# A change to a kernel

A Trainium2 kernel in raw Bass. Each change is traced through the code before it is run; then its result is given, and at the end why.

## The inputs

From the reference program:

~~~python
D_MODEL = 2048
BATCH = 1
SEQ = 256
DEPTH = 2
N_MIXERS = 2
N_HEADS = 16
HEAD_DIM = D_MODEL // N_HEADS
DSA_KV_HEADS = 4
DSA_GROUP = N_HEADS // DSA_KV_HEADS
IDX_HEADS = 16
IDX_DIM = 128
TOPK_MAX = 256
Q_BLOCK = 128
D_FF = 5632
CONV_WIDTH = 3
ROPE_THETA = 10000.0
NORM_EPS = 1e-6
N_A_LAYERS = (DEPTH + 1) // 2
N_B_LAYERS = DEPTH // 2
DSA_Q_COLS = N_HEADS * HEAD_DIM
DSA_KV_COLS = DSA_KV_HEADS * HEAD_DIM
DSA_QI_COLS = IDX_HEADS * IDX_DIM
DSA_KI_COLS = IDX_DIM
DSA_WI_COLS = IDX_HEADS
DSA_IN_COLS = DSA_Q_COLS + 2 * DSA_KV_COLS + DSA_QI_COLS + DSA_KI_COLS + DSA_WI_COLS
kernel_name = "hybrid_stickbreaking_dsa_convffn"
_drawn_inputs = setup_inputs
def setup_inputs(seed: int = 0) -> dict:
    key = jax.random.key(seed)
    ks = jax.random.split(key, 16)
    f32 = jnp.float32
    def nrm(k, shape, fan_in):
        return jax.random.normal(k, shape, f32) * (fan_in ** -0.5)
    def gain(k, shape):
        return 1.0 + 0.02 * jax.random.normal(k, shape, f32)
    return {
        "x": jax.random.normal(ks[0], (BATCH, SEQ, D_MODEL), f32),
        "attn_norm_g": gain(ks[1], (DEPTH, D_MODEL)),
        "ffn_norm_g": gain(ks[2], (DEPTH, D_MODEL)),
        "sb_w_qkv": nrm(ks[3], (N_A_LAYERS, D_MODEL, 3 * N_HEADS * HEAD_DIM), D_MODEL),
        "sb_w_o": nrm(ks[4], (N_A_LAYERS, N_HEADS * HEAD_DIM, D_MODEL), N_HEADS * HEAD_DIM),
        "dsa_w_in": nrm(ks[5], (N_B_LAYERS, D_MODEL, DSA_IN_COLS), D_MODEL),
        "dsa_q_norm_g": gain(ks[6], (N_B_LAYERS, HEAD_DIM)),
        "dsa_k_norm_g": gain(ks[7], (N_B_LAYERS, HEAD_DIM)),
        "dsa_ik_norm_g": gain(ks[8], (N_B_LAYERS, IDX_DIM)),
        "dsa_w_o": nrm(ks[9], (N_B_LAYERS, N_HEADS * HEAD_DIM, D_MODEL), N_HEADS * HEAD_DIM),
        "ffn_w_up": nrm(ks[10], (DEPTH, D_MODEL, 2 * D_FF), D_MODEL),
        "ffn_conv_w": nrm(ks[11], (DEPTH, CONV_WIDTH, 2 * D_FF), CONV_WIDTH),
        "ffn_conv_b": 0.01 * jax.random.normal(ks[12], (DEPTH, 2 * D_FF), f32),
        "ffn_w_down": nrm(ks[13], (DEPTH, D_FF, D_MODEL), D_FF),
    }
def setup_inputs(seed=0):
    import zlib
    import numpy as np
    out = dict(_drawn_inputs(seed))
    spreads = {}
    factors = {'dsa_q_norm_g': 8.0, 'dsa_k_norm_g': 8.0, 'dsa_ik_norm_g': 3.512, 'ffn_conv_b': 3.808}
    for name, (base, spread) in spreads.items():
        noise = np.random.default_rng([zlib.crc32(name.encode()), seed]).standard_normal(out[name].shape)
        drawn = base * np.exp(spread * noise) if base else spread * noise
        out[name] = __import__('jax').numpy.asarray(drawn.astype(out[name].dtype))
    for name, factor in factors.items():
        out[name] = (out[name] * factor).astype(out[name].dtype)
    return out
~~~

## The kernel

This version passes the check below. Parts that the changes do not touch are left out, as marked.

~~~python
from contextlib import ExitStack
import numpy as np
import concourse.bass as bass
from concourse import mybir
F32 = mybir.dt.float32
F32R = mybir.dt.float32r
ALU = mybir.AluOpType
ACT = mybir.ActivationFunctionType
AX = mybir.AxisListType
P = 128
D = 2048
T = 256
KT = D // P
# ... lines 14 to 20 left out
EPS = 1e-6
# ... lines 22 to 25 left out
RING = 4
# ... lines 27 to 42 left out
V_CONV = 4 * KT
V_DSA = V_CONV + 2 * UPG * 32
NV = V_DSA + 3
C_TRI, C_ONE, C_AVG, C_ID, C_SBM, C_CM, C_COS, C_SIN = 0, 128, 256, 384, 512, 640, 1024, 1280
NC = 1536
def build(nc, x_in, w_all, vecs_in, consts_in, out):
    with ExitStack() as ctx:
        def sb(name, shape, dt=F32, to=ctx):
            return to.enter_context(nc.sbuf_tensor(name, shape, dt))
        def sem(name):
            return ctx.enter_context(nc.semaphore(name))
        psum = ctx.enter_context(nc.psum_tensor("psum", [P, 8, 512], F32))
        raw = sb("raw", [P, RING, PIECE])
        w_hi = sb("w_hi", [P, RING, PIECE], F32R)
        w_lo = sb("w_lo", [P, RING, PIECE], F32R)
        xres = sb("xres", [P, KT, T])
        xg = sb("xg", [P, KT, 2 * T], F32R)
        vecs = sb("vecs", [P, NV + 1])
        avg_d = sb("avg_d", [P, P])
# ... lines 62 to 70 left out
        cst = sb("cst", [P, NC], F32, att_ctx)
# ... lines 72 to 86 left out
            az = sb("az", [P, 2, 384], F32, l0)
            sp = sb("sp", [P, 2, 384], F32, l0)
            aw = sb("aw", [P, 2, 384], F32, l0)
        l1 = att_ctx
        v_all = sb("v_all", [P, 2, 512], F32, l1)
        v_cur = sb("v_cur", [P, 2, P], F32, l1)
        k_all = sb("k_all", [P, KVH, T], F32, l1)
        ki = sb("ki", [P, T], F32, l1)
        tu = sb("tu", [P, 2, T], F32, l1)
        usq = sb("usq", [P, 2, T], F32, l1)
        rsn = sb("rsn", [P, 2, T], F32, l1)
        ra = sb("ra", [P, 2, T], F32, l1)
        rb = sb("rb", [P, 2, T], F32, l1)
        qr = sb("qr", [P, 2, T], F32, l1)
        rl = sb("rl", [P, 2, 384], F32, l1)
        score = sb("score", [P, 384], F32, l1)
        work = sb("work", [P, 384], F32, l1)
        cum = sb("cum", [P, 384], F32, l1)
        ones = sb("ones", [P, 256], F32, l1)
        top8 = sb("top8", [P, 2, 8], F32, l1)
        tk_n = sb("tk_n", [P, 2, 2], F32, l1)
        selm = sb("selm", [P, 384], F32R, l1)
        cmask2 = sb("cmask2", [P, 384], F32, l1)
        pr = sb("pr", [P, 2, 384], F32, l1)
        prt = sb("prt", [P, 2, 384], F32, l1)
        mx = sb("mx", [P, 2, 2], F32, l1)
        nmx = sb("nmx", [P, 2, 2], F32, l1)
        sums = sb("sums", [P, 2, 2], F32, l1)
        rc = sb("rc", [P, 2, 2], F32, l1)
        rope_c = sb("rope_c", [P, 3, T], F32, l1)
        rope_s = sb("rope_s", [P, 3, T], F32, l1)
        wi_t = sb("wi_t", [P, T], F32, l1)
        wi_s = sb("wi_s", [P, 2, NH], F32, l1)
        rcs = sb("rcs", [P, 2], F32, l1)
        raw_full = [sem(f"raw_full{s}") for s in range(RING)]
        hi_ready, lo_ready, piece_used = sem("hi_ready"), sem("lo_ready"), sem("piece_used")
        gains_in, vecs_in_s, avg_in, cst_in = sem("gains_loaded"), sem("vecs_loaded"), sem("avg_loaded"), sem("cst_loaded")
        x_loaded = [sem(f"x_loaded{g}") for g in range(4)]
        stored, pads_zero, ones_set = sem("stored"), sem("pads_zero"), sem("ones_set")
        acc_free, b_copied = sem("acc_free"), sem("b_copied")
        x_ready, sq_ready, sqsum_ready = sem("x_ready"), sem("sq_ready"), sem("sqsum_ready")
        xhi_ready, xg_ready = sem("xhi_ready"), sem("xg_ready")
        stat_ready, root_ready, rs_ready = sem("stat_ready"), sem("root_ready"), sem("rs_ready")
# ... lines 130 to 136 stand in the diff
        sp_sum, sp_hi, aw_exp, aw_hi = sem("sp_sum"), sem("sp_hi"), sem("aw_exp"), sem("aw_hi")
        z_ready, az_ready, e_ready, l_ready, sp_ready = (sem(n) for n in ("z_ready", "az_ready", "e_ready", "l_ready", "sp_ready"))
        la_ready, a_ready, o_ready = sem("la_ready"), sem("a_ready"), sem("o_ready")
        att_hi, att_ready = sem("att_hi"), sem("att_ready")
        v1_ready, vcur_ready = sem("v1_ready"), sem("vcur_ready")
        tables_ready = sem("tables_ready")
        wi_copied, wi_sum, wi_turned, rcs_s, wis_ready = (sem(n) for n in ("wi_copied", "wi_sum", "wi_turned", "rcs_s", "wis_ready"))
        rb_copied, rb_sum, rb_u, rb_sq = sem("rb_copied"), sem("rb_sum"), sem("rb_u"), sem("rb_sq")
        ms_ready, ln_ready, rsn_ready = sem("ms_ready"), sem("ln_ready"), sem("rsn_ready")
        terms, roped, qr_ready = sem("terms"), sem("roped"), sem("qr_ready")
        lg_ready, rl_ready, sc_half, sc_ready = sem("lg_ready"), sem("rl_ready"), sem("sc_half"), sem("sc_ready")
        topk_s = sem("topk_step")
        s_ready, mx_ready, nm_ready, p_ready, rc_ready, pn_ready = (sem(n) for n in ("s_ready", "mx_ready", "nm_ready", "p_ready", "rc_ready", "pn_ready"))
        tr_ready, pt_ready, av_ready = sem("tr_ready"), sem("pt_ready"), sem("av_ready")
        wg = w_all.rearrange("n p k -> p n k")
        tri, neg_one = cst[:, C_TRI:C_TRI + P], cst[:, C_ONE:C_ONE + P]
        avg_h, ident = cst[:, C_AVG:C_AVG + P], cst[:, C_ID:C_ID + P]
        cmask = cst[:, C_CM:C_CM + 384]
        cos_t, sin_t = cst[:, C_COS:C_COS + T], cst[:, C_SIN:C_SIN + T]
        THREE = ((0, 0), (0, 1), (1, 0))
        at, width = (0, 128), (128, 256)
        def f32(ap):
            return ap.bitcast(F32)
        def gain(m, tile):
            return vecs[:, bass.ds(V_GAIN + m * KT + tile, 1)]
        def times(i, n):
            return 0 if i is None else i * n
        block = ctx.enter_context(nc.Block())
        @block.sync
        def _(sp_q):
            for n in range(RING):
                sp_q.dma_start(raw[:, n, :], wg[:, n, :]).then_inc(raw_full[n], 16)
            loops = (NPIECES - RING) // RING
            with sp_q.Fori(0, loops) as i:
                for s in range(RING):
                    sp_q.wait_ge(lo_ready, i * RING + s + 1)
                    sp_q.dma_start(raw[:, s, :], wg[:, bass.ds(i * RING + RING + s, 1), :]).then_inc(raw_full[s], 16)
            for n in range(RING * (loops + 1), NPIECES):
                sp_q.wait_ge(lo_ready, n - RING + 1)
# ... lines 176 to 181 stand in the diff
                pool.dma_start(out[:, 4 * g:4 * g + 4, :], xres[:, 4 * g:4 * g + 4, :]).then_inc(stored, 16)
            pool.wait_ge(stored, 64)
        @block.scalar
        def _(act):
            def split(c, i=None, per=0):
                if c >= NPIECES:
                    return
                act.wait_ge(raw_full[c % RING], times(i, 16 * per // RING) + 16 * (c // RING + 1))
                if c >= RING or i is not None:
                    act.wait_ge(piece_used, times(i, per) + c - RING + 1)
                act.copy(w_hi[:, c % RING, :], raw[:, c % RING, :]).then_inc(hi_ready, 1)
            def norm(m, g):
                n = 4 * m + g
                if m == 0:
                    split(g)
                    act.wait_ge(x_loaded[g], 16)
                else:
                    act.wait_ge(x_ready, n - 4 + 1)
                for k in range(4):
                    act.activation(xg[:, 4 * g + k, 0:T], xres[:, 4 * g + k, :], ACT.Copy, scale=gain(m, 4 * g + k)).then_inc(xhi_ready, 1)
                if not (m == 0 and g == 0):
                    act.wait_ge(sqsum_ready, n)
                act.activation(conv[:, :, :], xres[:, 4 * g:4 * g + 4, :], ACT.Square).then_inc(sq_ready, 1)
            def root(m, bank):
                act.wait_ge(stat_ready, m + 1)
                act.activation(rs[:, :], psum[:, bank, 0:T + 2], ACT.Sqrt, bias=eps_ap).then_inc(root_ready, 1)
            def copy_b(group, bank0, last_piece):
                act.wait_ge(piece_used, last_piece + 1)
                if group:
                    act.wait_ge(x_ready, group)
                act.copy(part[:, :, :], psum[:, bank0:bank0 + 4, T:2 * T]).then_inc(b_copied, 1)
            def out_groups(base, per, m, e0=0, tail=None, head=None):
                for g in range(4):
                    for e in range(e0 if g == 0 else 0, per):
                        if head and g == 0:
                            head(e)
                        split(base + g * per + e + RING)
                        if tail and g == 0:
                            tail(e)
                        if g and e == 0 and m < 4:
                            norm(m, g - 1)
                    copy_b(4 * (m - 1) + g, 4 * (g % 2), base + g * per + per - 1)
# ... lines 224 to 234 stand in the diff
                    act.wait_ge(gains_in, 16)
                norm(0, g)
            def l0_ab(j):
                act.wait_ge(la_ready, j + 1)
                if not isinstance(j, int) or j > 0:
                    act.wait_ge(a_ready, j)
                act.activation(aw[:, :, :], psum[:, 5:7, 0:384], ACT.Exp).then_inc(aw_exp, 1)
                act.wait_ge(aw_exp, j + 1)
                if not isinstance(j, int) or j > 0:
                    act.wait_ge(o_ready, j)
                act.copy(aw_hl[:, :, 0, :], aw[:, :, :]).then_inc(aw_hi, 1)
            def l0_out(j):
                act.wait_ge(o_ready, j + 1)
# ... lines 248 to 255 stand in the diff
                        root(0, 7)
                        act.preload_act_table_set("natural_log_exp_and_others")
                    if e == 3 and not first:
                        l0_out(j - 1)
                    if e == 3:
                        act.wait_ge(piece_used, n0 + 4)
                        if not first:
                            act.wait_ge(q_ready, j)
                        act.copy(tq[:, :, :], psum[:, 0:2, T:2 * T]).then_inc(qb_copied, 1)
                    if e == 7:
                        act.wait_ge(piece_used, n0 + 8)
# ... lines 267 to 272 stand in the diff
                            if not first:
                                act.wait_ge(z_ready, j)
                            act.copy(dst[:, :, 0, :], src[:, :, :]).then_inc(done, 1)
                    if e == 9:
                        act.wait_ge(z_ready, j + 1)
                        if not first:
                            act.wait_ge(sp_sum, j)
                        act.activation(az[:, :, :], psum[:, 5:7, 0:384], ACT.Abs).then_inc(az_ready, 1)
                        act.wait_ge(az_ready, j + 1)
                        act.activation(az[:, :, :], az[:, :, :], ACT.Exp, scale=-1.0).then_inc(e_ready, 1)
                        act.wait_ge(e_ready, j + 1)
                        act.activation(az[:, :, :], az[:, :, :], ACT.Ln, bias=1.0).then_inc(l_ready, 1)
                    if e == 11:
                        act.wait_ge(sp_sum, j + 1)
                        if not first:
                            act.wait_ge(la_ready, j)
                        act.copy(sp_hl[:, :, 0, :], sp[:, :, :]).then_inc(sp_hi, 1)
                        act.wait_ge(piece_used, n0 + 12)
                        if not first:
                            act.wait_ge(o_ready, j)
                        act.wait_ge(rs_ready, 1)
                        for st in range(2):
                            last = act.activation(v_hl[:, st, 0, :], psum[:, 4, st * T:(st + 1) * T], ACT.Copy, scale=rs[:, T + st:T + st + 1])
                        last.then_inc(v_hi, 1)
            act.wait_ge(cst_in, 16)
            act.copy(idr[:, :], ident)
            act.copy(tri_r[:, :], tri)
            act.copy(neg_r[:, :], neg_one)
            act.copy(sbm_r[:, :], cst[:, C_SBM:C_SBM + P]).then_inc(id_ready, 1)
            l0_pair(0, None, 0, True)
            with act.Fori(1, PAIRS) as i:
                l0_pair(i, i, 12, False)
            def l0_tail(e):
                if e == 1:
                    l0_ab(PAIRS - 1)
                if e == 3:
                    l0_out(PAIRS - 1)
            out_groups(BASE_WO[0], 8, 1, 0, l0_tail)
            def conv_scalars(layer, i, val, k, j):
                return vecs[:, bass.ds(V_CONV + layer * UPG * 32 + times(i, 32) + val * 16 + k * 4 + j, 1)]
            def up_slot(layer, i, e, base):
                val = int(e >= 15)
                u = 2 * UPG * layer + 2 * i + val
                f = UPG * layer + i
                if e in (7, 15):
                    act.wait_ge(piece_used, base + 16 * i + e + 1)
                    act.copy(part[:, :, :], psum[:, 4 * val:4 * val + 4, T:2 * T]).then_inc(ub_copied, 1)
                if e in (8, 16):
                    act.wait_ge(up_scaled, u + 1)
                    for k in range(4):
                        last = act.activation(conv[:, k, :], upad[:, k, 0:T], ACT.Identity,
                                              scale=conv_scalars(layer, i, val, k, 0), bias=conv_scalars(layer, i, val, k, 3))
                    last.then_inc(tap0, 1)
                if e == 10:
                    act.wait_ge(tap2, u + 1)
                    act.activation(gates[:, :, :], conv[:, :, :], ACT.Silu).then_inc(silu_ready, 1)
                if e == 19:
                    act.wait_ge(gated, f + 1)
                    act.copy(hid[:, bass.ds(4 * i, 4), 0:T], gates[:, :, :]).then_inc(h_hi, 1)
            def mlp_layer(layer):
                base = BASE_WO[layer] + WO
                m = 1 + 2 * layer
                for e in range(7):
                    split(base + e + RING)
                    if e == 0:
                        norm(m, 3)
                    if e == 4:
                        root(m, 4)
                        act.preload_act_table_set("silu_and_others")
                if layer == 0:
                    act.wait_ge(vecs_in_s, 16)
                with act.Fori(0, UPG) as i:
                    for e in range(7, 23):
                        split(base + e + RING, i, 16)
                        up_slot(layer, i, e, base)
                out_groups(base + UP, FT // 2, 2 + 2 * layer, 7)
            mlp_layer(0)
            act.dma_start(cst[:, :], consts_in[:, 0:NC]).then_inc(cst_in, 16)
            def evac(B, bank0, nh, last_piece, nb):
                act.wait_ge(piece_used, last_piece + 1)
                if not (isinstance(B, int) and B == 0):
                    act.wait_ge(qr_ready, B)
                act.copy(tu[:, 0:nh, :], psum[:, bank0:bank0 + nh, T:2 * T]).then_inc(rb_copied, 1)
                if nb is not None:
                    act.wait_ge(rb_u, nb + 1)
                    act.activation(usq[:, 0:nh, :], tu[:, 0:nh, :], ACT.Square).then_inc(rb_sq, 1)
            def norm_scale(nh, nb):
                act.wait_ge(ms_ready, nb + 1)
                act.activation(rsn[:, 0:nh, :], psum[:, 5, 0:nh * T].rearrange("p (h t) -> p h t", h=nh), ACT.Ln, bias=eps_ap).then_inc(ln_ready, 1)
                act.wait_ge(ln_ready, nb + 1)
                act.activation(rsn[:, 0:nh, :], rsn[:, 0:nh, :], ACT.Exp, scale=-0.5).then_inc(rsn_ready, 1)
            def relu(t):
                act.wait_ge(lg_ready, t + 1)
                act.wait_ge(sc_ready, t + 1)
                act.activation(rl[:, :, :], psum[:, 6:8, 0:384], ACT.Relu).then_inc(rl_ready, 1)
            def exps(t):
                act.wait_ge(nm_ready, t + 1)
                for h in range(2):
                    for th in range(2):
                        c = slice(at[th], at[th] + width[th])
                        last = act.activation(pr[:, h, c], psum[:, 6 + h, c], ACT.Exp, bias=nmx[:, th, h:h + 1], scale=ATT_SCALE,
                                              accum_out=sums[:, th, h:h + 1])
                last.then_inc(p_ready, 1)
            def prt_copy(t):
                act.wait_ge(tr_ready, t + 1)
                act.copy(prt[:, :, :], psum[:, 6:8, 0:384]).then_inc(pt_ready, 1)
            def out_hi(t):
                act.wait_ge(av_ready, t + 1)
                act.copy(att[:, bass.ds(2 * t, 2), 0:T], psum[:, 4, :].rearrange("p (h t) -> p h t", h=2)).then_inc(att_hi, 1)
            def set_v(g):
                act.copy(v_cur[:, :, :], v_all[:, :, bass.ds(g * P, P)]).then_inc(vcur_ready, 1)
            for e in range(4):
                split(L1_QI0 + e + RING)
                if e == 0:
                    norm(2, 3)
                    act.wait_ge(cst_in, 32)
                    act.copy(idr[:, :], ident).then_inc(id_ready, 1)
            evac(0, 0, 2, L1_QI0 + 3, None)
            for e in range(4):
                split(L1_KI + e + RING)
                if e == 0:
                    root(2, 4)
                    act.preload_act_table_set("natural_log_exp_and_others")
                if e == 1:
                    evac(1, 2, 1, L1_KI + 1, 0)
            act.wait_ge(piece_used, L1_KI + 4)
            act.copy(wi_t[:, :], psum[:, 3, T:2 * T]).then_inc(wi_copied, 1)
            def block1(B, i, per, par, nb, prev_norm, t_relu, t_soft, t_av, base, v_g=None):
                for e in range(4):
                    if e == 0 and v_g is not None:
                        set_v(v_g)
                    if e == 0 and t_soft is not None:
                        exps(t_soft)
                    if e == 0 and t_relu is not None:
                        relu(t_relu)
                    split(base + e + RING, i, per)
                    if e == 1 and prev_norm is not None:
                        norm_scale(prev_norm[1], prev_norm[0])
                    if e == 2 and t_soft is not None:
                        prt_copy(t_soft)
                    if e == 3:
                        evac(B, 2 * par, 2, base + times(i, per) + 3, nb)
                        if t_av is not None:
                            out_hi(t_av)
            block1(2, None, 0, 0, None, (0, 1), None, None, None, L1_QI)
            with act.Fori(0, 3) as i:
                block1(3 + 2 * i, i, 8, 1, None, None, 2 * i, None, None, L1_QI + 4)
                block1(4 + 2 * i, i, 8, 0, None, None, 2 * i + 1, None, None, L1_QI + 8)
            for e in range(8):
                if e % 4 == 0:
                    relu(6 + e // 4)
                split(L1_V + e + RING)
            act.wait_ge(piece_used, L1_V + 8)
            for st in range(2):
# ... lines 427 to 454 left out
        def _(dve):
            def split(c, i=None, per=0):
                if c >= NPIECES:
                    return
                dve.wait_ge(hi_ready, times(i, per) + c + 1)
                dve.tensor_tensor(w_lo[:, c % RING, :], raw[:, c % RING, :], f32(w_hi[:, c % RING, :]), ALU.subtract).then_inc(lo_ready, 1)
            def norm(m, g):
                n = 4 * m + g
                if m == 0:
                    split(g)
                for k in range(4):
                    dve.wait_ge(xhi_ready, 4 * n + k + 1)
                    last = dve.scalar_tensor_tensor(out=xg[:, 4 * g + k, T:2 * T], in0=xres[:, 4 * g + k, :], scalar=gain(m, 4 * g + k),
                                                    in1=f32(xg[:, 4 * g + k, 0:T]), op0=ALU.mult, op1=ALU.subtract)
                last.then_inc(xg_ready, 1)
                dve.wait_ge(sq_ready, n + 1)
                dve.tensor_reduce(gates[:, g, :], conv[:, :, :].rearrange("p k t -> p t k"), AX.X, ALU.add).then_inc(sqsum_ready, 1)
            def recip(m):
                dve.wait_ge(root_ready, m + 1)
                dve.reciprocal(rs[:, :], rs[:, :]).then_inc(rs_ready, 1)
            def add_group(o, g, bank0):
                dve.wait_ge(b_copied, o + 1)
                dve.tensor_tensor(part[:, :, :], psum[:, bank0:bank0 + 4, 0:T], part[:, :, :], ALU.add).then_inc(acc_free, 1)
                dve.wait_ge(acc_free, GROUPS * (o // 8) + (4 + 2 * UPG) * (o // 4 % 2) + g + 1)
                dve.tensor_tensor(xres[:, 4 * g:4 * g + 4, :], xres[:, 4 * g:4 * g + 4, :], part[:, :, :], ALU.add).then_inc(x_ready, 1)
            def out_groups(base, per, m, e0=0, tail=None, head=None):
                for g in range(4):
                    for e in range(e0 if g == 0 else 0, per):
                        if head and g == 0:
                            head(e)
                        split(base + g * per + e + RING)
                        if tail and g == 0:
                            tail(e)
                        if g and e == 1 and m < 4:
                            norm(m, g - 1)
                    add_group(4 * (m - 1) + g, g, 4 * (g % 2))
            dve.wait_ge(gains_in, 16)
            for g in range(4):
                norm(0, g)
            def l0_out(j):
                dve.wait_ge(att_hi, j + 1)
                dst = att[:, bass.ds(2 * j, 2), :]
                dve.tensor_tensor(dst[:, :, T:2 * T], psum[:, 7, :].rearrange("p (h t) -> p h t", h=2), f32(dst[:, :, 0:T]),
                                  ALU.subtract).then_inc(att_ready, 1)
            def l0_aw_lo(j):
                dve.wait_ge(aw_hi, j + 1)
                dve.tensor_tensor(aw_hl[:, :, 1, :], aw[:, :, :], f32(aw_hl[:, :, 0, :]), ALU.subtract).then_inc(a_ready, 1)
            def over_heads(ap, n=2):
                return ap.unsqueeze(1).to_broadcast([P, n, T])
# ... lines 504 to 510 stand in the diff
                        dve.tensor_scalar(rsq[:, :], rs[:, 0:T], ATT_SCALE, None, ALU.mult).then_inc(rsq_ready, 1)
                        dve.wait_ge(rsq_ready, 1)
                    if e == 1 and not first:
                        l0_aw_lo(j - 1)
                    if e == 3 and not first:
                        l0_out(j - 1)
                    for at_e, b_done, tmp, summed, scale, dst, done, bank in (
                            (3, qb_copied, tq, q_sum, rsq[:, :], q0, q_scaled, 0), (7, kb_copied, tk, k_sum, rs[:, 0:T], k0, k_scaled, 2)):
                        if e == at_e:
                            dve.wait_ge(b_done, j + 1)
# ... lines 521 to 526 stand in the diff
                            dve.tensor_tensor(dst[:, :, 1, :], src[:, :, :], f32(dst[:, :, 0, :]), ALU.subtract).then_inc(done, 1)
                    if e == 10:
                        dve.wait_ge(l_ready, j + 1)
                        dve.scalar_tensor_tensor(out=sp[:, :, :], in0=psum[:, 5:7, 0:384], scalar=0.0, in1=az[:, :, :],
                                                 op0=ALU.max, op1=ALU.add).then_inc(sp_sum, 1)
                    if e == 11:
                        dve.wait_ge(sp_hi, j + 1)
                        dve.tensor_tensor(sp_hl[:, :, 1, :], sp[:, :, :], f32(sp_hl[:, :, 0, :]), ALU.subtract).then_inc(sp_ready, 1)
                        dve.wait_ge(v_hi, j + 1)
                        for st in range(2):
                            last = dve.scalar_tensor_tensor(out=v_hl[:, st, 1, :], in0=psum[:, 4, st * T:(st + 1) * T], scalar=rs[:, T + st:T + st + 1],
                                                            in1=f32(v_hl[:, st, 0, :]), op0=ALU.mult, op1=ALU.subtract)
                        last.then_inc(v_ready, 1)
            l0_pair(0, None, 0, True)
            with dve.Fori(1, PAIRS) as i:
                l0_pair(i, i, 12, False)
            def l0_tail(e):
                if e == 1:
                    l0_aw_lo(PAIRS - 1)
                if e == 3:
                    l0_out(PAIRS - 1)
            out_groups(BASE_WO[0], 8, 1, 0, l0_tail)
            def conv_scalars(layer, i, val, k, j):
                return vecs[:, bass.ds(V_CONV + layer * UPG * 32 + times(i, 32) + val * 16 + k * 4 + j, 1)]
            def up_slot(layer, i, e):
                val = int(e >= 15)
                u = 2 * UPG * layer + 2 * i + val
                f = UPG * layer + i
                if e in (7, 15):
                    dve.wait_ge(ub_copied, u + 1)
                    dve.tensor_tensor(part[:, :, :], psum[:, 4 * val:4 * val + 4, 0:T], part[:, :, :], ALU.add).then_inc(acc_free, 1)
                    dve.wait_ge(acc_free, GROUPS * layer + 4 + 2 * i + val + 1)
                    dve.tensor_tensor(upad[:, :, 2:T + 2], part[:, :, :], over_heads(rs[:, 0:T], 4), ALU.mult).then_inc(up_scaled, 1)
                if e in (9, 17):
                    dve.wait_ge(tap0, u + 1)
                    for j, done in ((1, tap1), (2, tap2)):
                        for k in range(4):
                            last = dve.scalar_tensor_tensor(out=conv[:, k, :], in0=upad[:, k, j:j + T], scalar=conv_scalars(layer, i, val, k, j),
# ... lines 565 to 574 left out
            def mlp_layer(layer):
                base = BASE_WO[layer] + WO
                m = 1 + 2 * layer
                if layer == 0:
                    dve.wait_ge(pads_zero, 1)
                    dve.wait_ge(vecs_in_s, 16)
                for e in range(7):
                    if e == 1:
                        norm(m, 3)
                    split(base + e + RING)
# ... lines 585 to 587 left out
                with dve.Fori(0, UPG) as i:
                    for e in range(7, 23):
                        split(base + e + RING, i, 16)
                        up_slot(layer, i, e)
                out_groups(base + UP, FT // 2, 2 + 2 * layer, 7)
            mlp_layer(0)
            def evac(B, bank0, nh, nb):
                dve.wait_ge(rb_copied, B + 1)
                dve.tensor_tensor(tu[:, 0:nh, :], psum[:, bank0:bank0 + nh, 0:T], tu[:, 0:nh, :], ALU.add).then_inc(rb_sum, 1)
                if nb is not None:
                    dve.wait_ge(rb_sum, B + 1)
                    dve.tensor_tensor(tu[:, 0:nh, :], tu[:, 0:nh, :], over_heads(rs[:, 0:T], nh), ALU.mult).then_inc(rb_u, 1)
            def rope(B, nh, nb, c_t, s_t, dst, after=None, parts=(0, 1)):
                if 0 in parts:
                    if nb is None:
# ... lines 603 to 611 left out
                    if nb is not None:
                        dve.tensor_tensor(ra[:, 0:nh, :], ra[:, 0:nh, :], rb[:, 0:nh, :], ALU.add).then_inc(roped, 1)
                if 1 in parts:
                    if after is not None:
                        dve.wait_ge(*after)
                    if nb is None:
# ... lines 618 to 668 left out
                                                                op0=ALU.is_le, op1=ALU.mult))
                    both(lambda th, c: dve.tensor_tensor(work[:, c], work[:, c], score[:, c], ALU.add))
                    both(lambda th, c: dve.scalar_tensor_tensor(out=selm[:, c], in0=work[:, c], scalar=BIG, in1=cmask2[:, c],
                                                                op0=ALU.mult, op1=ALU.add))
            def maxes(t):
                dve.wait_ge(s_ready, t + 1)
                for th in range(2):
                    last = dve.tensor_reduce(mx[:, th, :], psum[:, 6:8, at[th]:at[th] + width[th]], AX.X, ALU.max)
                last.then_inc(mx_ready, 1)
                dve.wait_ge(mx_ready, t + 1)
                dve.tensor_scalar(nmx[:, :, :], mx[:, :, :], -ATT_SCALE, None, ALU.mult).then_inc(nm_ready, 1)
            def normalise(t):
                dve.wait_ge(p_ready, t + 1)
                dve.reciprocal(rc[:, :, :], sums[:, :, :]).then_inc(rc_ready, 1)
                dve.wait_ge(rc_ready, t + 1)
                for h in range(2):
                    for th in range(2):
                        c = slice(at[th], at[th] + width[th])
                        last = dve.tensor_scalar(pr[:, h, c], pr[:, h, c], rc[:, th, h:h + 1], None, ALU.mult)
                last.then_inc(pn_ready, 1)
            def out_lo(t):
                dve.wait_ge(att_hi, PAIRS + t + 1)
                dst = att[:, bass.ds(2 * t, 2), :]
                dve.tensor_tensor(dst[:, :, T:2 * T], psum[:, 4, :].rearrange("p (h t) -> p h t", h=2), f32(dst[:, :, 0:T]),
                                  ALU.subtract).then_inc(att_ready, 1)
            def index_weights():
                dve.wait_ge(wi_turned, 1)
                dve.wait_ge(rcs_s, 1)
                for th in range(2):
                    last = dve.tensor_scalar(wi_s[:, th, :], psum[:, 4, th * P:th * P + NH], rs[:, T + th:T + th + 1], rcs[:, th:th + 1],
                                             ALU.mult, ALU.mult)
                last.then_inc(wis_ready, 1)
                dve.wait_ge(wis_ready, 1)
            for e in range(4):
                if e == 1:
                    norm(2, 3)
                split(L1_QI0 + e + RING)
                if e == 2:
                    dve.wait_ge(cst_in, 32)
                    for n in range(3):
                        dve.tensor_scalar(rope_c[:, n, :], cos_t, vecs[:, V_DSA + n:V_DSA + n + 1], None, ALU.mult)
                        last = dve.tensor_scalar(rope_s[:, n, :], sin_t, vecs[:, V_DSA + n:V_DSA + n + 1], None, ALU.mult)
                    last.then_inc(tables_ready, 1)
                    dve.tensor_scalar(cmask2[:, :], cmask, -BIG, None, ALU.add).then_inc(tables_ready, 1)
                    dve.memset(score[:, :], 0.0).then_inc(sc_ready, 1)
                    dve.memset(ones[:, :], 1.0).then_inc(ones_set, 1)
                    dve.wait_ge(ones_set, 1)
                    dve.wait_ge(tables_ready, 2)
            evac(0, 0, 2, None)
            for e in range(4):
                split(L1_KI + e + RING)
                if e == 0:
                    recip(2)
                    dve.wait_ge(rs_ready, 3)
                    dve.tensor_scalar(rcs[:, :], rs[:, T:T + 2], WI_SCALE, None, ALU.mult).then_inc(rcs_s, 1)
                    rope_prev(0, "qi")
                if e == 1:
                    evac(1, 2, 1, 0)
            dve.wait_ge(wi_copied, 1)
            dve.tensor_tensor(wi_t[:, :], psum[:, 3, 0:T], wi_t[:, :], ALU.add).then_inc(wi_sum, 1)
            def block1(B, i, per, par, nb, prev, t_score, t_soft, t_av, base, extra=None):
                for e in range(4):
                    if e == 0 and t_soft is not None:
                        maxes(t_soft)
                        normalise(t_soft)
                    split(base + e + RING, i, per)
                    if e == 0 and t_score is not None:
                        add_scores(t_score)
                    if e == 1 and prev is not None:
                        rope_prev(B - 1, *prev)
                    if e == 3:
                        evac(B, 2 * par, 2, nb)
                        if t_av is not None:
                            out_lo(t_av)
                    if extra is not None:
                        extra(e)
            block1(2, None, 0, 0, None, ("ki", 0), None, None, None, L1_QI, lambda e: index_weights() if e == 2 else None)
# ... lines 746 to 748 left out
            for e in range(8):
                split(L1_V + e + RING)
# ... lines 751 to 788 left out
        def _(pe):
            def mm(o, lhsT, rhs, start=False):
                return pe.matmul(o, lhsT, rhs, start=start, stop=True, skip_group_check=True)
            def proj(c, i, per, bank0, act_in, kts, k0_, cols, first):
                pe.wait_ge(lo_ready, times(i, per) + c + 1)
                s = c % RING
# ... lines 795 to 801 left out
            def proj_tokens(c, i, per, places, kts, k0_, cols, first):
                pe.wait_ge(lo_ready, times(i, per) + c + 1)
                s = c % RING
# ... lines 805 to 814 left out
            def stat(m, bank):
                pe.wait_ge(sqsum_ready, 4 * (m + 1))
                if m == 0:
                    pe.wait_ge(avg_in, 16)
                for g in range(4):
                    mm(psum[:, bank, 0:T], avg_d[:, :], gates[:, g, :], g == 0)
                for th in range(2):
                    for g in range(4):
                        last = mm(psum[:, bank, T + th:T + th + 1], gates[:, g, th * P:(th + 1) * P], avg_d[:, 0:1])
                last.then_inc(stat_ready, 1)
            def out_groups(base, layer, per, src, n0, ready, tail=None):
                for g in range(4):
                    n = GROUPS * layer + n0 + g
                    if g >= 2 or n0:
                        pe.wait_ge(acc_free, n - 1)
                    for e in range(per):
                        if g == 0:
                            ready(e)
                        proj(base + g * per + e, None, 0, 4 * (g % 2), src, 2, 2 * e, 512, e == 0)
# ... lines 834 to 867 left out
            def l0_pair(j, i, per, first):
                c0 = 0 if i is not None else 12 * j
                for e in range(12):
# ... lines 871 to 875 left out
                    if kind < 2:
                        proj(c0 + e, i, per, 2 * kind, xg, 4, 4 * q, 256, q == 0)
                    else:
                        proj_tokens(c0 + e, i, per, ((psum[:, 4, 0:T], True), (psum[:, 4, T:2 * T], False)), 4, 4 * q, 256, q == 0)
# ... lines 880 to 902 left out
            def up_body(layer, i, fi, base, m):
                for e in range(16):
                    if e % 8 == 0:
                        pe.wait_ge(acc_free, GROUPS * layer + 3 + 2 * i + e // 8)
                    if m is not None and e < 8 and e % 2 == 0:
                        pe.wait_ge(xg_ready, 4 * m + e // 2 + 1)
                    if m is not None and e == 8:
                        pe.wait_ge(root_ready, m + 1)
                    proj(base + e, fi, 16, 4 * (e // 8), xg, 2, 2 * (e % 8), 512, e % 8 == 0)
                    if m is not None and e == 4:
                        pe.wait_ge(acc_free, GROUPS * layer + 4)
                        stat(m, 4)
            def mlp_layer(layer):
                base = BASE_WO[layer] + WO
                up_body(layer, 0, None, base, 1 + 2 * layer)
                with pe.Fori(1, UPG) as i:
                    up_body(layer, i, i, base, None)
                out_groups(base + UP, layer, FT // 2, hid, 4 + 2 * UPG,
                           lambda e: pe.wait_ge(h_ready, UPG * layer + e // 2 + 1))
# ... lines 922 to 966 left out
            def block1(B, i, per, par, prev_nh, prev_nb, t_log, t_score, g_score, t_tr, n_v, base):
# ... lines 968 to 973 left out
                for e in range(4):
                    proj(base + e, i, per, 2 * par, xg, 4, 4 * e, 256, e == 0)
                    if e == 1 and prev_nb is not None:
# ... lines 977 to 979 left out
                    if e == 2 and t_tr is not None:
                        transposes(t_tr)
                    if e == 3:
                        if t_log is not None:
                            logits(t_log)
                        if t_tr is not None:
                            values(t_tr, n_v)
                        if t_score is not None:
# ... lines 988 to 1034 left out
def _constants():
    s = np.arange(P)
    c = np.zeros((P, NC + P), np.float32)
# ... lines 1038 to 1049 left out
    c[:, NC:NC + P] = 1.0 / D
    return c
def kernel(x, attn_norm_g, ffn_norm_g, sb_w_qkv, sb_w_o, dsa_w_in, dsa_q_norm_g, dsa_k_norm_g, dsa_ik_norm_g, dsa_w_o,
# ... lines 1053 to 1062 left out
    q, k, v, qi, kk, wi = np.split(win, np.cumsum([D, kv, kv, D, P]), axis=1)
    def mlp(layer):
        up = a["up"][layer]
        both = np.concatenate([_pieces(up[:, :FF], 2, 512), _pieces(up[:, FF:], 2, 512)], axis=1)
        return flat(both, _pieces(a["dn"][layer], 2, 512))
# ... lines 1068 to 1078 left out
    vecs = np.concatenate(gains + [taps, np.stack(dsa, axis=1), np.full((P, 1), EPS, np.float32)], axis=1)
    ins = {
        "x_in": a["x"][0].T.reshape(KT, P, T).transpose(1, 0, 2),
        "w_all": w_all,
        "vecs_in": vecs,
        "consts_in": _constants(),
# ... lines 1085 to 1093 left out
~~~

## The check

Each version is built for the chip and then run in the instruction-level simulator with its race detector on. The run must end, and the outputs must be finite and agree with the reference within bounds. A version can fail by a data race, a semaphore race, a deadlock, NaN or inf, wrong values, a read of memory that it has not written, or a refusal by the build. The simulator fills memory that was never written with NaN and refuses most reads of bytes that still belong to an earlier tile.

## Change 1, to the kernel above

~~~diff
--- before.py
+++ after.py
@@ -130,7 +130,6 @@
         rsq_ready, id_ready = sem("rsq_ready"), sem("id_ready")
         ub_copied, up_scaled, tap0, tap1, tap2 = sem("ub_copied"), sem("up_scaled"), sem("tap0"), sem("tap1"), sem("tap2")
         silu_ready, gated, h_hi, h_ready = sem("silu_ready"), sem("gated"), sem("h_hi"), sem("h_ready")
-        up_sum = sem("up_sum")
         qb_copied, kb_copied, q_sum, k_sum = sem("qb_copied"), sem("kb_copied"), sem("q_sum"), sem("k_sum")
         q_scaled, k_scaled, q_hi, k_hi = sem("q_scaled"), sem("k_scaled"), sem("q_hi"), sem("k_hi")
         q_ready, k_ready, v_hi, v_ready = sem("q_ready"), sem("k_ready"), sem("v_hi"), sem("v_ready")
@@ -176,6 +175,11 @@
                 sp_q.dma_start(raw[:, n % RING, :], wg[:, n, :]).then_inc(raw_full[n % RING], 16)
         @block.gpsimd
         def _(pool):
+            for g in range(1, 4):
+                pool.dma_start(xres[:, 4 * g:4 * g + 4, :], x_in[:, 4 * g:4 * g + 4, :]).then_inc(x_loaded[g], 16)
+            pool.dma_start(avg_d[:, :], consts_in[:, NC:NC + P]).then_inc(avg_in, 16)
+            pool.dma_start(cst[:, :], consts_in[:, 0:NC]).then_inc(cst_in, 16)
+            pool.dma_start(vecs[:, V_CONV:], vecs_in[:, V_CONV:]).then_inc(vecs_in_s, 16)
             pool.memset(upad[:, :, 0:2], 0.0).then_inc(pads_zero, 1)
             for g in range(4):
                 pool.wait_ge(x_ready, 12 + g + 1)
@@ -224,11 +228,6 @@
             eps_ap = vecs[:, NV:NV + 1]
             act.dma_start(vecs[:, 0:V_CONV], vecs_in[:, 0:V_CONV]).then_inc(gains_in, 16)
             act.dma_start(xres[:, 0:4, :], x_in[:, 0:4, :]).then_inc(x_loaded[0], 16)
-            for g in range(1, 4):
-                act.dma_start(xres[:, 4 * g:4 * g + 4, :], x_in[:, 4 * g:4 * g + 4, :]).then_inc(x_loaded[g], 16)
-            act.dma_start(avg_d[:, :], consts_in[:, NC:NC + P]).then_inc(avg_in, 16)
-            act.dma_start(vecs[:, V_CONV:], vecs_in[:, V_CONV:]).then_inc(vecs_in_s, 16)
-            act.dma_start(cst[:, :], consts_in[:, 0:NC]).then_inc(cst_in, 16)
             act.preload_act_table_set("natural_log_exp_and_others")
             for g in range(4):
                 if g == 0:
@@ -248,8 +247,9 @@
                 act.copy(att[:, bass.ds(2 * j, 2), 0:T], psum[:, 7, :].rearrange("p (h t) -> p h t", h=2)).then_inc(att_hi, 1)
             def l0_pair(j, i, per, first):
                 for e in range(12):
-                    split((0 if i is not None else 12 * j) + e + RING, i, per)
                     n0 = 12 * j
+                    if e != 7:
+                        split((0 if i is not None else n0) + e + RING, i, per)
                     if e == 1 and not first:
                         l0_ab(j - 1)
                     if e == 2 and first:
@@ -267,6 +267,7 @@
                         if not first:
                             act.wait_ge(k_ready, j)
                         act.copy(tk[:, :, :], psum[:, 2:4, T:2 * T]).then_inc(kb_copied, 1)
+                        split((0 if i is not None else n0) + e + RING, i, per)
                     for at_e, scaled, src, dst, done in ((4, q_scaled, q0, q_hl, q_hi), (8, k_scaled, k0, k_hl, k_hi)):
                         if e == at_e:
                             act.wait_ge(scaled, j + 1)
@@ -504,7 +505,8 @@
             def l0_pair(j, i, per, first):
                 n0 = None if i is not None else 12 * j
                 for e in range(12):
-                    split((0 if i is not None else 12 * j) + e + RING, i, per)
+                    if e != 7:
+                        split((0 if i is not None else 12 * j) + e + RING, i, per)
                     if e == 2 and first:
                         recip(0)
                         dve.wait_ge(rs_ready, 1)
@@ -521,6 +523,8 @@
                             dve.tensor_tensor(tmp[:, :, :], psum[:, bank:bank + 2, 0:T], tmp[:, :, :], ALU.add).then_inc(summed, 1)
                             dve.wait_ge(summed, j + 1)
                             dve.tensor_tensor(dst[:, :, :], tmp[:, :, :], over_heads(scale), ALU.mult).then_inc(done, 1)
+                    if e == 7:
+                        split((0 if i is not None else 12 * j) + e + RING, i, per)
                     for at_e, hi, src, dst, done in ((5, q_hi, q0, q_hl, q_ready), (8, k_hi, k0, k_hl, k_ready)):
                         if e == at_e:
                             dve.wait_ge(hi, j + 1)
~~~

### Trace

1. The diff, in order.
- Semaphore `up_sum` is removed.
- The gpsimd queue gains six DMAs: `xres` groups 1 to 3 (`x_loaded[1..3]`), `avg_d` (`avg_in`), `cst` (`cst_in`), `vecs[:, V_CONV:]` (`vecs_in_s`), all ahead of the `upad` memset.
- The scalar queue loses those six. Their order there was x groups, avg, vecs tail, cst. The new order is x groups, avg, cst, vecs tail.
- ACT `l0_pair`: the `split` of e == 7 moves behind the copy into `tk` (`kb_copied`).
- DVE `l0_pair`: the `split` of e == 7 moves behind the K add and scale (`k_sum`, `k_scaled`).

2. `up_sum`: no printed line waits on or increments it. The up path counts `acc_free` instead (`dve.wait_ge(acc_free, GROUPS * layer + 4 + 2 * i + val + 1)`). Lines 565 to 574 and parts of the PE stream are left out, so a remaining use cannot be excluded there. Nothing printed depends on the name.

3. Does the moved ACT split deadlock in the first pair? With j = 0 and n0 = 0, e = 0..6 convert pieces 4..10. At e = 7 ACT waits `piece_used` >= 8, which needs PE to finish pieces 0..7. Those need `lo_ready` >= 8, and DVE has already split through piece 10. ACT then copies `tk`, increments `kb_copied` to 1, and only then does `split(11)`: `raw_full[3]` >= 16*(2+1) = 48 and `piece_used` >= 8. The sync queue's load of piece 11 needs `lo_ready` >= 8, already met. The ACT side proceeds.

4. DVE at e = 7: it waits `kb_copied` >= 1, given by ACT before ACT's own split, so no circle forms. It adds, waits `k_sum`, scales with `k_scaled`, then `split(11)` waits `hi_ready` >= 12, which ACT's moved split supplies. At e = 8 ACT does `split(12)` with `piece_used` >= 9, needing piece 8, whose low half exists. It then waits `k_scaled` >= 1, already given. The order agrees on both engines.

5. Loop trips: for i = 5, ACT's split has c = 11, per = 12, so it waits `piece_used` >= 60 + 8 = 68, equal to n0 + 8 with n0 = 60. `raw_full[3]` is 5*48 + 48 = 288. The extra wait `k_ready` >= 5 concerns pair 4, whose K low halves DVE wrote at e = 8 of that trip. The last trip differs only in i. Each slot of `w_hi` and `w_lo` is still protected: piece c waits for use of piece c - 4, and the DVE write follows `hi_ready`. Both engines still handle pieces in order 10, 11, 12, so the counts name the same pieces.

6. DMA engine legality: gpsimd may issue plain SBUF loads of equal dtype. `xres`, `avg_d`, `cst` and `vecs` are SBUF tensors fed from DRAM. `x_loaded[1..3]` are waited at 16 in ACT's `norm(0, g)`; DVE reads `xres` only after `xhi_ready`. `avg_d` is read by PE after `pe.wait_ge(avg_in, 16)`. These reads have their own waits.

7. `cst_in`: the first +16 now comes from the gpsimd queue and the second from `act.dma_start(cst...)` after `mlp_layer(0)`. ACT executed `act.wait_ge(cst_in, 16)` long before issuing the second, so the increments are ordered. Readers of the second load wait for 32. The Trainium skill does not say that one semaphore may not serve both descriptor generators in turn. Its DMA page asks for value 0 at first DMA use, which holds for the semaphore's first use.

8. `upad` memset: it carried no wait before and carries none now. DVE waits `pads_zero` >= 1 before `upad` is used. The six DMAs ahead of it need no wait that could block the pool queue.

9. The vecs tail: which bytes does it bring, and who reads them first? `vecs` has NV + 1 columns and the DMA writes `vecs[:, V_CONV:]`, so it includes column NV. The host array ends in `np.full((P, 1), EPS)`, and `eps_ap = vecs[:, NV:NV + 1]`. The gains DMA covers only `0:V_CONV`, so column NV comes from the tail DMA alone.

10. First read of column NV: `root(0, 7)` on ACT, in the first pair under `if e == 2 and first`: `act.activation(rs..., ACT.Sqrt, bias=eps_ap)`. Its wait is `stat_ready` >= 1. ACT's waits before it are `gains_in`, `x_loaded[0..3]`, the `raw_full`, `piece_used` and `sqsum_ready` counts, `cst_in` >= 16, and `stat_ready`. `vecs_in_s` is first waited by ACT in `mlp_layer(0)`, many instructions later.

11. Does another engine carry the order? `stat_ready` comes from PE, whose `stat` waited `sqsum_ready` and `avg_in`. DVE, up to then, waited `gains_in`, `hi_ready`, `xhi_ready`, `sq_ready`, and it too waits `vecs_in_s` only in `mlp_layer(0)`. No printed path contains the tail's completion.

12. In the earlier version the tail was issued on the scalar queue immediately before `cst`, and ACT waited `cst_in` >= 16 before `l0_pair(0, ...)`. Under a queue-order model that wait covered the tail. The Trainium skill's DMA page states that completion is not FIFO per issuing engine, so on the chip that cover was thin; its being passed means that the checker credits the earlier DMA on the queue. In the new order `cst` is issued before the tail, and the `x_loaded` and `avg_in` DMAs precede it as well. Every waited gpsimd DMA is therefore older than the tail. Even with queue order credited, nothing orders the tail write before the bias read.

13. What appears first? PE's statistic needs all four x groups, squares, reductions and `avg_d`, so the small tail load probably lands in time and the value would be right. If it were late, the read would meet unwritten NaN bytes. In either timing the DMA write and ACT read of column NV are unordered, and the race detector compares order rather than arrival.

14. Weighing: the moved splits close on `kb_copied` preceding `split` in both streams, and `cst_in` closes on ACT's own wait. The one open place is column NV of `vecs`, written by the gpsimd tail DMA and read by `root(0, 7)` with no wait on `vecs_in_s`. This is missing on every schedule. An unwritten read is possible only with late arrival and ranks below. The forecast is a data race on `vecs`.

Verdict before the run: it fails with a data race (chance of passing: 7 in 100).

### Result

The version failed with a data race.

~~~text
RaceCondition: Single-core race (core 0)
READ(vecs) without proper synchronization with prior op WRITE(vecs) that updates vecs_loaded to 16, but this READ only waited on vecs_loaded >= 0. The prior op is SDMA packets on SWDGE queue 0 (qPoolDynamic) engines 0,1,2,3,4,5,6,7,8,9,10,11,12,13,14,15 (#5 on engine 0).
Prior Instruction I-110 :  PL DMACopy out=[dt.float32@vecs_set+64:[[772, 128], [1, 708]]] in=[dt.float32@vecs_in_set+64:[[772, 128], [1, 708]]] queue=qPoolDynamic mode=Copy oob_is_err=True cce_op=AluOpType.bypass single_packet=False ant_dge_precooked=False  update:S[vecs_loaded]+=16
Current Instruction I-177 : ACT Activation wait:S[stat_ready]>=1 out=[dt.float32@rs_set:[[258, 128], [1, 258]]] in=[dt.float32@psum_set+3584:[[4096, 128], [1, 258]], dt.float32@vecs_set+771:[[772, 128], [1, 1]], 1, 0] func=ActivationFunctionType.Sqrt  update:S[root_ready]++1
~~~

## Trying a fix

Steps 9 to 12 found this: I-110 is the tail load, `vecs_loaded` is `vecs_in_s`, and offset 771 in I-177 is column NV, read as `eps_ap` in `root(0, 7)`. ACT must wait for 16 itself; restoring the old issue order would lean on queue order alone.

~~~diff
--- before.py
+++ after.py
@@ -297,4 +297,5 @@
                         last.then_inc(v_hi, 1)
             act.wait_ge(cst_in, 16)
+            act.wait_ge(vecs_in_s, 16)
             act.copy(idr[:, :], ident)
             act.copy(tri_r[:, :], tri)
~~~

The wait stands on ACT ahead of `l0_pair(0, None, 0, True)`, so `root(0, 7)` and every later use of `eps_ap` on ACT follow the full 16. The tail load waits on nothing, so no circle can form, and no count changes. What remains is a second fault behind the first, likeliest in the moved splits where they meet left-out PE lines; steps 3 to 5 hold for the printed ones, so a pass is likely. Chance of passing: 88 in 100.

The patched version stopped with an error in the simulator.

~~~text
RuntimeError: Attempt to update semaphore #110 cst_loaded but it's being used by a software dma
~~~

### A second try, on top of the first

The race on `vecs` is no longer reported; the run now stops at a fault behind it. `cst_loaded` is `cst_in`. Change 1 moved its first +16 onto the gpsimd queue, a software DMA, while the reload after `mlp_layer(0)` still gives the second +16 from `act.dma_start`, a hardware-generated one. Step 7 held the two to be compatible because they are ordered; the simulator refuses the mixture regardless of order. No other printed semaphore is shared so. To share `cst_in`, both loads must use one kind. A new semaphore would strand any left-out wait for 32, so the reload moves to gpsimd. There it needs the order that ACT's place gave: `copy_b` runs for groups 0 to 7 by the end of `mlp_layer(0)`, so `b_copied` >= 8 marks that point.

~~~diff
--- before.py
+++ after.py
@@ -182,4 +182,6 @@
             pool.dma_start(vecs[:, V_CONV:], vecs_in[:, V_CONV:]).then_inc(vecs_in_s, 16)
             pool.memset(upad[:, :, 0:2], 0.0).then_inc(pads_zero, 1)
+            pool.wait_ge(b_copied, 8)
+            pool.dma_start(cst[:, :], consts_in[:, 0:NC]).then_inc(cst_in, 16)
             for g in range(4):
                 pool.wait_ge(x_ready, 12 + g + 1)
@@ -350,5 +352,4 @@
                 out_groups(base + UP, FT // 2, 2 + 2 * layer, 7)
             mlp_layer(0)
-            act.dma_start(cst[:, :], consts_in[:, 0:NC]).then_inc(cst_in, 16)
             def evac(B, bank0, nh, last_piece, nb):
                 act.wait_ge(piece_used, last_piece + 1)
~~~

Both +16 of `cst_in` now come from gpsimd, and the waits for 16 and 32 keep their meaning. The eighth `b_copied` follows ACT's waits on `piece_used` and `x_ready`, so the reload inherits the old order. The memset and first loads stand ahead of the new wait, so nothing ACT needs earlier is held back. A left-out increment of `b_copied` could shift the count, but DVE's `o + 1` agrees with eight. A hidden fault in the moved splits remains possible. Chance of passing: 86 in 100.

The patched version passed the check.

The pass confirms both faults gone from the simulator; the patched version was not run on a chip. The patch cures them. `act.wait_ge(vecs_in_s, 16)` stands earlier than the first reader needs: directly before `root(0, 7)` would keep ACT's constant copies free of the tail. The reload could instead have had its own semaphore, with the waits for 32 changed; the objection to that guessed at left-out lines. Its issue now also awaits the eighth `b_copied` copy's completion.

## Why change 1 failed

The rule, from the Trainium skill's DMA page, is that landed data is shown by a full completion increment: the DMA's own, or that of a later DMA whose increments come after the first one's writes on every engine that the first one used. Before the change the tail was issued on the scalar queue just before `cst`, and the wait on that later load likely satisfied the checker. A chip is exposed too: a late tail gives a wrong bias. The old cover was sound on a chip too. By the same page completion is not FIFO per issuing engine in general, but each engine's increment lands only after every earlier write from that engine. Both loads span 128 partitions, so both use all 16 engines, and `cst_in` at 16 came after the tail's writes.

The second run adds a rule of the simulator: a semaphore in use by a software DMA may not be updated by a hardware-generated one as well, even when waits put the two in order.

The trace in hindsight. The forecast was right about the data race. Steps 9 to 11 decided it, and step 12 named what had protected the read. Step 7 is wrong, and with it the part of step 14 that says `cst_in` closes: the order of the two increments holds, but the first try's run refused one semaphore for both kinds of DMA. Step 7 saw the two kinds and took the order of the increments as enough. Step 14's "one open place" is false for the same reason.

Step 2 leaned on left-out lines for `up_sum`; the patched version passed without it, so no use remained. Step 12's reading of the checker's queue credit is an inference that fits the results. Its remark that the cover was thin on the chip is false, and the first try's "ACT must wait for 16 itself" is too strict: with the tail issued before `cst` on one queue, the wait for `cst_in` orders the tail on a chip as well. Step 13's early landing of the tail is a guess, not run. The moved splits stay in the patched version, which clears them in the simulator.

To carry over. When DMAs are reordered or moved to another queue, list each column that each one writes, including a constant packed at the end, and check that its first reader waits, itself or through the increment of another engine that has waited, for that DMA's own semaphore, or for that of a later DMA on the same queue whose full count comes after the first one's writes on every engine that it used. Then check that no semaphore is left shared between a software DMA and a hardware-generated one.
